# A change to a kernel

A Trainium2 kernel in Tile for eight cores. Each change is traced through the code before it is run; then its result is given, and at the end why.

## The inputs

From the reference program:

~~~python
D_MODEL = 1024
BATCH = 1
SEQ = 512
DEPTH = 2
N_Q_HEADS = 8
N_KV_HEADS = 2
Q_PER_KV = N_Q_HEADS // N_KV_HEADS
HEAD_DIM = 64
WINDOW = 128
ATTN_BLOCK = 128
ATTN_Q_WIDTH = N_Q_HEADS * HEAD_DIM
ATTN_KV_WIDTH = N_KV_HEADS * HEAD_DIM
N_RET_HEADS = 8
RET_KEY_DIM = 32
RET_VAL_DIM = 64
RET_CHUNK = 128
RET_QK_WIDTH = N_RET_HEADS * RET_KEY_DIM
RET_V_WIDTH = N_RET_HEADS * RET_VAL_DIM
D_FF_DENSE = 2816
N_EXPERTS = 8
TOP_K = 2
D_FF_EXPERT = 1408
N_DENSE_LAYERS = (DEPTH + 1) // 2
N_MOE_LAYERS = DEPTH // 2
IN_SIZES = (ATTN_Q_WIDTH, ATTN_KV_WIDTH, ATTN_KV_WIDTH,
            RET_QK_WIDTH, RET_QK_WIDTH, RET_V_WIDTH, RET_V_WIDTH, RET_V_WIDTH,
            2 * D_MODEL)
IN_WIDTH = sum(IN_SIZES)
DEEPNORM_ALPHA = (2 * DEPTH) ** 0.25
DEEPNORM_BETA = (8 * DEPTH) ** -0.25
LN_EPS = 1e-5
GN_EPS = 1e-5
NEG_INF = -1e30
kernel_name = 'hybrid_swa_retention_moe_deepnorm'
~~~

The reference program's inputs, by name, type and shape, before any split over the cores:

~~~text
x: bfloat16 [1, 512, 1024]
ln_emb_g: bfloat16 [1024]
ln_emb_b: bfloat16 [1024]
w_in: bfloat16 [2, 1024, 4864]
b_gate: bfloat16 [2, 2048]
sink_logits: bfloat16 [2, 8]
decay_fwd: bfloat16 [2, 8]
decay_bwd: bfloat16 [2, 8]
w_o_attn: bfloat16 [2, 512, 1024]
w_o_ret: bfloat16 [2, 512, 1024]
w_out: bfloat16 [2, 1024, 1024]
ln1_g: bfloat16 [2, 1024]
ln1_b: bfloat16 [2, 1024]
ffn_w1: bfloat16 [1, 1024, 2816]
ffn_w3: bfloat16 [1, 1024, 2816]
ffn_w2: bfloat16 [1, 2816, 1024]
router_w: bfloat16 [1, 1024, 8]
router_b: bfloat16 [1, 8]
moe_w1: bfloat16 [1, 8, 1024, 1408]
moe_w3: bfloat16 [1, 8, 1024, 1408]
moe_w2: bfloat16 [1, 8, 1408, 1024]
ln2_g: bfloat16 [2, 1024]
ln2_b: bfloat16 [2, 1024]
~~~

## The kernel

This version passes the check below.

~~~python
import math
import ml_dtypes
import numpy as np
from concourse import mybir
import concourse.bass as bass
G8 = [list(range(8))]
A = mybir.AluOpType
F = mybir.ActivationFunctionType
BF = mybir.dt.bfloat16
F32 = mybir.dt.float32
AX = mybir.AxisListType
CORES = ("core_a", "core_b", "hbm")
ALPHA = 4.0 ** 0.25
EPS = 1e-5
def input_shard_spec():
    return {
        "x": (None, CORES, None),
        "sink_logits": (None, CORES),
        "decay_fwd": (None, CORES),
        "decay_bwd": (None, CORES),
        "ffn_w1": (None, None, CORES),
        "ffn_w3": (None, None, CORES),
        "ffn_w2": (None, CORES, None),
        "moe_w1": (None, None, None, CORES),
        "moe_w3": (None, None, None, CORES),
        "moe_w2": (None, None, CORES, None),
    }
def _tables():
    bf = ml_dtypes.bfloat16
    eye = np.eye(128)
    cen = np.zeros((128, 128))
    one64 = np.zeros((128, 128))
    for h in range(2):
        s = slice(64 * h, 64 * h + 64)
        cen[s, s] = np.eye(64) - 1.0 / 64
        one64[s, s] = 1.0 / 64
    onesD = np.full((128, 128), 1.0 / 1024)
    fold = np.zeros((128, 128))
    for p in range(128):
        fold[p, 64 + p % 64] = 1.0
    ahi = np.float32(np.asarray(ALPHA, bf))
    cst = np.concatenate([eye, cen, one64, onesD, fold, ahi * eye, (ALPHA - ahi) * eye], axis=1).astype(bf)
    q = np.arange(128)[:, None]
    kk = np.arange(384)[None, :]
    dist = np.abs(kk - 128 - q)
    ali = np.stack([np.where(dist <= 128, -8.0 * 2.0 ** -(h + 1) * dist, -1e30) for h in range(8)]).astype(bf)
    j = np.arange(128)[:, None]
    u = np.arange(512)[None, :]
    df = u - j
    db = j + 384 - u
    dif = np.concatenate([np.maximum(df, 0), np.maximum(db, 0)], axis=1).astype(np.float16)
    msk = np.concatenate([df >= 0, db > 0], axis=1).astype(bf)
    gsel = np.zeros((128, 1408))
    for e in range(8):
        gsel[e, 176 * e:176 * e + 176] = 1.0
    return cst, ali, dif, msk, gsel.astype(bf)
def kernel(tc, ins, outs):
    nc = tc.nc
    V, S, P, T, SP = nc.vector, nc.scalar, nc.gpsimd, nc.tensor, nc.sync
    out = outs[0]
    pid = nc.partition_id()
    cst_np, ali_np, dif_np, msk_np, gsel_np = _tables()
    cst_d = nc.inline_tensor(cst_np, name="cst_tab")
    ali_d = nc.inline_tensor(ali_np, name="ali_tab")
    dif_d = nc.inline_tensor(dif_np, name="dif_tab")
    gsel_d = nc.inline_tensor(gsel_np[0:8], name="gsel_tab")
    msk_d = nc.inline_tensor(msk_np, name="msk_tab")
    def LD(gate, **kw):
        return after(SP.dma_start(**kw), gate)
    def after(dma, ins_):
        if ins_ is not None:
            tc.add_manual_dep(
                dma.ins, ins_.ins.name,
                mybir.DependencyInfo(mybir.DependencyClass.Sync, mybir.DependencyReason.DATA), reason="load order")
        return dma
    fixed = {"PE": False, "ACT": False}
    last = {}
    def chain(eng, ins_):
        if fixed[eng] and eng in last:
            tc.add_manual_dep(
                ins_.ins, last[eng].ins.name,
                mybir.DependencyInfo(mybir.DependencyClass.NoSync, mybir.DependencyReason.SCHED_ONLY), reason="queue order")
        last[eng] = ins_
        return ins_
    def MM(*a, **kw):
        return chain("PE", T.matmul(*a, **kw))
    def TP(*a):
        return chain("PE", T.transpose(*a))
    def ACT(*a, **kw):
        return chain("ACT", S.activation(*a, **kw))
    def CP(*a):
        return chain("ACT", S.copy(*a))
    def sigmoid(dst, src, tmp, nbias=0.0):
        ACT(tmp, src, F.Exp, bias=nbias, scale=-1.0)
        ACT(tmp, tmp, F.Ln, bias=1.0)
        ACT(dst, tmp, F.Exp, scale=-1.0)
    import contextlib
    with contextlib.ExitStack() as st:
        cp = st.enter_context(tc.sbuf_pool(name="const", bufs=1))
        wp = st.enter_context(tc.sbuf_pool(name="weights", bufs=1))
        ap = st.enter_context(tc.sbuf_pool(name="acts", bufs=1))
        kp = st.enter_context(tc.sbuf_pool(name="work", bufs=1))
        pp = st.enter_context(tc.psum_pool(name="ps", bufs=1))
        def psum(dt=F32, cols=512, tag="b"):
            return pp.tile([128, cols], dt, name=tag, tag=tag, bufs={"b": 5, "g": 2, "z": 1}[tag])
        def hcols(ap, h):
            return ap.rearrange("p (r t) -> p r t", r=8)[:, :, 32 * h:32 * h + 32]
        xin = ap.tile([64, 1024], BF, name="xin")
        SP.dma_start(out=xin[:], in_=ins["x"][0])
        cst = cp.tile([128, 7, 128], BF, name="cst")
        S.dma_start(out=cst[:].rearrange("p a b -> p (a b)"), in_=cst_d[:, :])
        eye, cen, one64, onesD, fold, ahi, alo = [cst[:, i, :] for i in range(7)]
        lnp = cp.tile([128, 10, 8], BF, name="lnp")
        prow = cp.tile([16, 128], BF, name="prow")
        P.dma_start(out=prow[0:8, :], in_=ins["ln_emb_g"].rearrange("(k p) -> k p", k=8))
        P.dma_start(out=prow[8:16, :], in_=ins["ln_emb_b"].rearrange("(k p) -> k p", k=8))
        prow2 = cp.tile([68, 128], BF, name="prow2")
        sc = cp.tile([128, 3, 2], BF, name="sc")
        rbb = cp.tile([64, 8], BF, name="rbb")
        rw = cp.tile([128, 8, 8], BF, name="rw")
        def load_win(l, gate=None):
            w = wp.tile([128, 8, 768], BF, name=f"win{l}")
            src = ins["w_in"][l]
            def sect(a, b, s):
                return src[:, a:b].rearrange("(k p) (s c) -> p k s c", k=8, s=s)
            LD(gate, out=w[:, :, 0:64], in_=src[:, bass.ds(pid * 64, 64)].rearrange("(k p) c -> p k c", k=8))
            s2 = src[:, 768:1280].rearrange("(k p) (s c) -> p k s c", k=8, s=2)
            for s in range(2):
                LD(gate, out=w[:, :, 128 * s + 64:128 * s + 96],
                             in_=src[:, bass.ds(pid * 32 + (768 + 256 * s), 32)].rearrange("(k p) c -> p k c", k=8))
            for s in range(2):
                LD(gate, out=w[:, :, 128 + 128 * s:192 + 128 * s],
                             in_=src[:, bass.ds((pid // 4) * 64 + (512 + 128 * s), 64)].rearrange("(k p) c -> p k c", k=8))
            for s in range(3):
                LD(gate, out=w[:, :, 320 + 64 * s:384 + 64 * s],
                             in_=src[:, bass.ds(pid * 64 + (1280 + 512 * s), 64)].rearrange("(k p) c -> p k c", k=8))
            return w
        def load_wgate(l, w, gate):
            src = ins["w_in"][l]
            for s in range(2):
                LD(gate, out=w[:, :, 512 + 128 * s:640 + 128 * s],
                             in_=src[:, bass.ds(pid * 128 + (2816 + 1024 * s), 128)].rearrange("(k p) c -> p k c", k=8))
        win0 = load_win(0)
        for i, nm in enumerate(("ln1_g", "ln1_b", "ln2_g", "ln2_b")):
            SP.dma_start(out=prow2[16 * i:16 * i + 16, :], in_=ins[nm].rearrange("l (k p) -> (l k) p", k=8))
        SP.dma_start(out=prow2[64:68, :], in_=ins["b_gate"].rearrange("l (s c) -> (l s) c", s=2)[:, bass.ds(pid * 128, 128)])
        for i, nm in enumerate(("sink_logits", "decay_fwd", "decay_bwd")):
            SP.dma_start(out=sc[:, i, :], in_=ins[nm].rearrange("a b -> (a b)").partition_broadcast(128))
        SP.dma_start(out=rbb[:], in_=ins["router_b"].rearrange("a b -> (a b)").partition_broadcast(64))
        SP.dma_start(out=rw[:], in_=ins["router_w"][0].rearrange("(k p) e -> p k e", k=8))
        S.preload_act_table_set("natural_log_exp_and_others")
        def lnexp(gi, bi, eng=V):
            lnx = kp.tile([128, 2, 8, 32], BF, name="lnx", bufs=2)
            eng.tensor_copy(lnx[:, 0, :, :], lnp[:, gi, :].unsqueeze(2).to_broadcast([128, 8, 32]))
            eng.tensor_copy(lnx[:, 1, :, :], lnp[:, bi, :].unsqueeze(2).to_broadcast([128, 8, 32]))
            return lnx
        def ln(zb, lnx, name, res):
            def wt(nm, dt=BF, shape=(128, 8, 32)):
                return kp.tile(list(shape), dt, name=nm, bufs=2)
            xo = ap.tile([128, 8, 32], BF, name=name)
            st1 = psum()
            for k in range(8):
                MM(st1[:, 0:32], lhsT=onesD, rhs=zb[:, k, :], start=(k == 0), stop=(k == 7))
            zc = wt("zc")
            V.tensor_tensor(zc[:], zb[:], st1[:, 0:32].unsqueeze(1).to_broadcast([128, 8, 32]), A.subtract)
            sq = wt("sq")
            V.tensor_tensor(sq[:], zc[:], zc[:], A.mult)
            zg = wt("zg")
            V.tensor_tensor(zg[:], zc[:], lnx[:, 0, :, :], A.mult)
            yield
            st2 = psum()
            for k in range(8):
                MM(st2[:, 0:32], lhsT=onesD, rhs=sq[:, k, :], start=(k == 0), stop=(k == 7))
            lv = wt("lv", F32, (128, 32))
            ACT(lv[:], st2[:, 0:32], F.Ln, bias=EPS)
            rs = wt("rs", BF, (128, 32))
            ACT(rs[:], lv[:], F.Exp, scale=-0.5)
            xn = wt("xn")
            V.tensor_tensor(xn[:], zg[:], rs[:].unsqueeze(1).to_broadcast([128, 8, 32]), A.mult)
            V.tensor_tensor(xo[:], xn[:], lnx[:, 1, :, :], A.add)
            res.append(xo)
        def drain(g):
            for _ in g:
                pass
        def residual(pz, xs):
            for i, a in enumerate((ahi, alo)):
                MM(pz, lhsT=a, rhs=xs[:].rearrange("p k t -> p (k t)"), start=(i == 0), stop=False)
        def warm(n):
            ps = psum()
            for _ in range(n):
                MM(ps[:], lhsT=eye, rhs=cst[:, 0:4, :].rearrange("p a b -> p (a b)"), start=True, stop=True)
        def exchange(dst, src, how, pat):
            with tc.collective(replica_groups=G8, shared_outs=[dst], sems=1) as cc:
                (rv,) = cc.sems
                inc = cc.remote_dma_broadcast_einops(dst, src, remote_sem=rv, **{how: pat})
                trig = cc.last_trigger
                cc.wait_inc(rv, inc, acquire=[dst])
            return trig
        def gather_x(xs, h):
            xt = ap.tile([128, 8, 256], BF, name=f"xT{h}")
            trig = exchange(xt[:], xs[:].rearrange("p k t -> p (k t)"), "repeat", "R p f -> S p R f")
            return xt[:].rearrange("p r (k t) -> p r k t", k=8), trig
        def mixer(l, xT, xs, win, wo, wout, bg, mid=None):
            def proj(ps, cs, h, rows=128):
                for k in range(8):
                    MM(hcols(ps[0:rows, :], h), lhsT=win[:, k, cs], rhs=xh[h][:, :, k, :], start=(k == 0), stop=(k == 7))
            fixed["PE"] = fixed["ACT"] = True
            xh = [xT[0]()]
            pq = [psum(), psum()]
            pg, pgt0 = psum(tag="g"), psum(tag="g")
            GATE = [slice(512, 640), slice(640, 768)]
            for ti in range(2):
                proj(pq[ti], slice(128 * ti, 128 * ti + 96), 0, 96)
            next(bg, None)
            proj(pg, slice(384, 512), 0)
            next(bg, None)
            proj(pgt0, GATE[0], 0)
            drain(bg)
            xh.append(xT[1]())
            qk = []
            for ti in range(2):
                proj(pq[ti], slice(128 * ti, 128 * ti + 96), 1, 96)
                t = ap.tile([96, 512], BF, name=f"qk{ti}")
                (CP if ti else V.tensor_copy)(t[:], pq[ti][0:96, :])
                qk.append(t)
            qT, kT = qk
            proj(pg, slice(384, 512), 1)
            tg = kp.tile([128, 512], F32, name="th", bufs=2)
            sigmoid(tg[:], pg[:], tg[:])
            af, ab, rsc = [], [], []
            for J in range(4):
                ps = psum()
                MM(ps[:], lhsT=kT[64:96, 128 * J:128 * J + 128], rhs=qT[64:96, :], start=True, stop=True)
                rsc.append(ps)
            for J in range(4):
                a = ap.tile([128, 512], BF, name=f"af{J}", tag=f"t{J}")
                V.tensor_tensor(a[:, 128 * J:], rsc[J][:, 128 * J:], dec[l][:, 0:512 - 128 * J], A.mult)
                b = ap.tile([128, 512], BF, name=f"ab{J}", tag=f"t{J + 4}")
                w = 128 * (J + 1)
                V.tensor_tensor(b[:, 0:w], rsc[J][:, 0:w], dec[l][:, 512 + 384 - 128 * J:512 + 384 - 128 * J + w], A.mult)
                af.append(a)
                ab.append(b)
            pv = psum()
            for tt in range(4):
                for k in range(8):
                    for r in range(2):
                        for h in range(2):
                            o = 64 * r + 32 * h
                            MM(pv[o:o + 32, 128 * tt:128 * tt + 128], lhsT=xh[h][:, 2 * tt + r, k, :], rhs=win[:, k, 256:384], start=(k == 0), stop=(k == 7), tile_position=(0, o))
            v = ap.tile([128, 4, 128], BF, name="v")
            CP(v[:].rearrange("p a b -> p (a b)"), pv[:])
            gs = ap.tile([128, 8, 2, 64], BF, name="gs", tag="xin")
            def gate_sig(pgt, gi):
                t = kp.tile([128, 512], F32, name="th", bufs=2)
                sigmoid(gs[:, :, gi, :], pgt[:].rearrange("p (s t) -> p s t", s=8), t[:].rearrange("p (s t) -> p s t", s=8), nbg[:, 2 * l + gi:2 * l + gi + 1])
            proj(pgt0, GATE[0], 1)
            asc = []
            for n in range(4):
                k0, k1 = max(0, n - 1), min(3, n + 1)
                w = 128 * (k1 - k0 + 1)
                ps = psum()
                o = 128 * (k0 - (n - 1))
                MM(ps[:, 0:w], lhsT=eye, rhs=ali[:, o:o + w], start=True, stop=False)
                MM(ps[:, 0:w], lhsT=qT[0:64, 128 * n:128 * n + 128], rhs=kT[0:64, 128 * k0:128 * k0 + w], start=False, stop=True)
                asc.append((ps, k0, w))
            mx = kp.tile([128, 4], F32, name="mx")
            for n in range(4):
                V.reduce_max(mx[:, n:n + 1], asc[n][0][:, 0:asc[n][2]], AX.X)
            nm = kp.tile([128, 4], F32, name="nm")
            V.tensor_scalar(nm[:], mx[:], -0.125, nsk[:, l:l + 1], A.mult, A.min)
            sg = ap.tile([128, 512], BF, name="sg")
            V.tensor_tensor(sg[:], tg[:], pg[:], A.mult)
            gate_sig(pgt0, 0)
            py = psum()
            for i in range(4):
                MM(py[0:64, 128 * i:512], lhsT=v[:, i, 64:128], rhs=af[i][:, 128 * i:512], start=(i == 0), stop=(i == 3))
                J = 3 - i
                MM(py[64:128, 0:128 * (J + 1)], lhsT=v[:, J, 64:128], rhs=ab[J][:, 0:128 * (J + 1)], start=(i == 0), stop=(i == 3))
            yb = kp.tile([128, 512], BF, name="yb")
            sq = kp.tile([128, 512], BF, name="ysq")
            lv = kp.tile([128, 512], F32, name="ylv", tag="th", bufs=2)
            rs = kp.tile([128, 512], BF, name="yrs")
            gsg = kp.tile([128, 512], BF, name="gsg")
            yn = kp.tile([128, 512], BF, name="yn")
            hs = ap.tile([128, 512], BF, name="hs")
            C2 = [slice(0, 256), slice(256, 512)]
            for c in C2:
                CP(yb[:, c], py[:, c])
            pgt1 = psum(tag="g")
            proj(pgt1, GATE[1], 0)
            pc = psum()
            for c in C2:
                MM(pc[:, c], lhsT=cen, rhs=yb[:, c], start=True, stop=True)
            for c in C2:
                ACT(sq[:, c], pc[:, c], F.Square)
            proj(pgt1, GATE[1], 1)
            pvv = psum()
            for c in C2:
                MM(pvv[:, c], lhsT=one64, rhs=sq[:, c], start=True, stop=True)
            den = kp.tile([128, 4], F32, name="den")
            p = kp.tile([128, 4, 384], BF, name="p", tag="p")
            for n in range(4):
                ps, k0, w = asc[n]
                ACT(p[:, n, 0:w], ps[:, 0:w], F.Exp, bias=nm[:, n:n + 1], scale=0.125, accum_out=den[:, n:n + 1])
            es = kp.tile([128, 4], F32, name="es")
            ACT(es[:], nm[:], F.Exp, bias=sk[:, l:l + 1])
            for c in C2:
                ACT(lv[:, c], pvv[:, c], F.Ln, bias=EPS)
                ACT(rs[:, c], lv[:, c], F.Exp, scale=-0.5)
            warm(4)
            dn = kp.tile([128, 4], F32, name="dn")
            V.tensor_tensor(dn[:], den[:], es[:], A.add)
            rd = kp.tile([128, 4], F32, name="rd")
            V.reciprocal(rd[:], dn[:])
            pn = kp.tile([128, 4, 384], BF, name="pn")
            for n in range(4):
                w = asc[n][2]
                V.tensor_scalar(pn[:, n, 0:w], p[:, n, 0:w], rd[:, n:n + 1], None, A.mult)
            pT = []
            for half in range(2):
                pt = psum(BF, 1024)
                c0 = 0
                t = kp.tile([128, 640], BF, name=f"pTs{half}")
                for n in (2 * half, 2 * half + 1):
                    _, k0, w = asc[n]
                    pT.append((t, c0, k0, w // 128))
                    for c in range(w // 128):
                        TP(pt[:, c0:c0 + 128], pn[:, n, 128 * c:128 * c + 128], eye)
                        c0 += 128
                V.tensor_copy(t[:], pt[:, 0:640])
            for c in C2:
                V.tensor_tensor(gsg[:, c], rs[:, c], sg[:, c], A.mult)
                V.tensor_tensor(yn[:, c], pc[:, c], gsg[:, c], A.mult)
            po = psum()
            for n in range(4):
                t, c0, k0, nb = pT[n]
                for c in range(nb):
                    MM(po[0:64, 128 * n:128 * n + 128], lhsT=v[:, k0 + c, 0:64], rhs=t[:, c0 + 128 * c:c0 + 128 * c + 128], start=(c == 0), stop=(c == nb - 1))
            CP(hs[0:64, :], po[0:64, :])
            pf = psum()
            for c in C2:
                MM(pf[:, c], lhsT=fold, rhs=yn[:, c], start=True, stop=True)
                V.tensor_copy(hs[64:128, c], pf[64:128, c])
            hr = ap.tile([128, 8, 64], BF, name="hr")
            exchange(hr[:], hs[:].rearrange("p (s t) -> p s t", s=8), "rearrange", "R p S f -> S p R f")
            gate_sig(pgt1, 1)
            grec = ap.tile([128, 8, 128], BF, name="grec")
            first = exchange(grec[:], gs[:].rearrange("p s g t -> p s (g t)"), "rearrange", "R p S f -> S p R f")
            warm(5)
            if mid is not None:
                mid()
            grv = grec[:].rearrange("p r (g t) -> p r g t", g=2)
            lnx = lnexp(2 + l, 4 + l)
            pz = psum(tag="z")
            zv = pz[:].rearrange("p (d t) -> p d t", d=8)
            for h in range(2):
                for i, a in enumerate((ahi, alo)):
                    MM(zv[:, :, 32 * h:32 * h + 32], lhsT=a, rhs=xs[h][:], start=(h == 0 and i == 0), stop=False)
            mg = [kp.tile([128, 4, 64], BF, name=f"mg{i}") for i in range(2)]
            u1 = kp.tile([128, 8, 64], BF, name="u1")
            u2 = kp.tile([128, 8, 64], BF, name="u2")
            for half in range(2):
                ds = slice(4 * half, 4 * half + 4)
                pa, pr = psum(), psum()
                for d in range(4 * half, 4 * half + 4):
                    cs = slice(64 * (d % 4), 64 * (d % 4) + 64)
                    for i in range(8):
                        MM(pa[:, cs], lhsT=wo[0:64, i, 128 * d:128 * d + 128], rhs=hr[0:64, i, :], start=(i == 0), stop=(i == 7))
                        MM(pr[:, cs], lhsT=wo[64:128, i, 128 * d:128 * d + 128], rhs=hr[64:128, i, :], start=(i == 0), stop=(i == 7))
                V.tensor_tensor(u1[:, ds, :], pa[:, 0:256].rearrange("p (d t) -> p d t", d=4), grv[:, ds, 0, :], A.mult)
                V.tensor_tensor(u2[:, ds, :], pr[:, 0:256].rearrange("p (d t) -> p d t", d=4), grv[:, ds, 1, :], A.mult)
                V.tensor_tensor(mg[half][:], u1[:, ds, :], u2[:, ds, :], A.add)
            for k in range(8):
                for d in range(8):
                    MM(pz[:, 64 * d:64 * d + 64], lhsT=wout[:, k, 128 * d:128 * d + 128], rhs=mg[k // 4][:, k % 4, :], start=False, stop=(k == 7 and d == 7))
            def tail(h):
                zb = kp.tile([128, 8, 32], BF, name="zb", bufs=2)
                (CP if h == 0 else V.tensor_copy)(zb[:], zv[:, :, 32 * h:32 * h + 32])
                yield
                yield from ln(zb, lnx, f"xm{h}", xo)
            xo = []
            t0, t1 = tail(0), tail(1)
            next(t0)
            next(t1)
            warm(2)
            next(t0)
            next(t1)
            warm(3)
            drain(t0)
            xT0 = gather_x(xo[0], 0)
            drain(t1)
            xT1 = gather_x(xo[1], 1)
            warm(5)
            return xo, [xT0[0], xT1[0]], first, xT1[1]
        def ffn(up, n, rows, w2, xs, gi, bi, fill, sent):
            lnx = lnexp(gi, bi)
            xo = []
            def down(h, hid, bg):
                yrs = []
                for q in range(2):
                    ys = ap.tile([128, 8, 4, 32], BF, name=f"ys{q}")
                    g = 4 if n < 4 else 2
                    for d0 in range(0, 4, g):
                        pss = [psum() for _ in range(g)]
                        for part in ((0, n - 1), (n - 1, n)):
                            for i in range(g):
                                d = 4 * q + d0 + i
                                for k in range(*part):
                                    r = rows(k)
                                    MM(pss[i][:, 0:256], lhsT=w2[0:r, k, 128 * d:128 * d + 128], rhs=hid[k][0:r, :], start=(k == 0), stop=(k == n - 1))
                        for i in range(g):
                            (CP if i % 2 else V.tensor_copy)(ys[:, :, d0 + i, :], pss[i][:, 0:256].rearrange("p (s t) -> p s t", s=8))
                        next(bg, None)
                    yr = ap.tile([128, 8, 128], BF, name=f"yr{q}")
                    sent(h, q, exchange(yr[:], ys[:].rearrange("p s d t -> p s (d t)"), "rearrange", "R p S f -> S p R f"))
                    yrs.append(yr)
                return yrs
            def finish(h, yrs, last_half):
                pz = psum(tag="z")
                residual(pz[:, 0:256], xs[h])
                for q in range(2):
                    for r in range(8):
                        MM(pz[:, 128 * q:128 * q + 128], lhsT=eye, rhs=yrs[q][:, r, :], start=False, stop=(q == 1 and r == 7))
                zb = kp.tile([128, 8, 32], BF, name="zb", bufs=2)
                CP(zb[:].rearrange("p d t -> p (d t)"), pz[:, 0:256])
                yield
                yield from ln(zb, lnx, f"xa{h}", xo)
                yield from fill(h, xo[h])
            fixed["PE"] = fixed["ACT"] = True
            none = iter(())
            hid = [up(0, none), None]
            head = up(1, none, start=True)
            y0 = down(0, hid[0], none)
            bg = finish(0, y0, False)
            hid[1] = up(1, bg, head=head)
            y1 = down(1, hid[1], bg)
            drain(bg)
            return xo, finish(1, y1, True)
        def glu(ps, r, name, extra=None):
            pa, pb = ps[0:r, 0:256], ps[0:r, 256:512]
            t = kp.tile([128, 256], F32, name="tu", bufs=2)
            sigmoid(t[0:r, :], pa, t[0:r, :])
            u = kp.tile([128, 256], BF, name="glu_u", bufs=2)
            V.tensor_tensor(u[0:r, :], t[0:r, :], pa, A.mult)
            h = ap.tile([128, 256], BF, name=name, tag=f"t{name[3:]}" if name[:3] == "h0_" else name)
            if extra is None:
                V.tensor_tensor(h[0:r, :], u[0:r, :], pb, A.mult)
            else:
                u2 = kp.tile([128, 256], BF, name="glu_v", bufs=2)
                V.tensor_tensor(u2[0:r, :], u[0:r, :], pb, A.mult)
                V.tensor_tensor(h[0:r, :], u2[0:r, :], extra, A.mult)
            return h
        def upper(xT, w1, w3, n, rows, lead, gate=None):
            def mm(ps, h, j, w):
                r = rows(j)
                for k in range(8):
                    MM(ps[0:r, 256 * w:256 * w + 256], lhsT=(w1, w3)[w][:, k, 128 * j:128 * j + r], rhs=xT[h][:, :, k, :], start=(k == 0), stop=(k == 7))
            def act(ps, h, j):
                ex = None
                if gate is not None:
                    pG = psum()
                    gate(pG, h, j)
                    ex = pG[:, 0:256]
                return glu(ps, rows(j), f"h{h}_{j}", ex)
            def up(h, bg, start=False, head=None):
                if start:
                    ps = psum()
                    mm(ps, h, 0, 0)
                    mm(ps, h, 0, 1)
                    return ps
                lag = 0 if gate is None else (2 if h == 0 else 1)
                out_, wait = [], []
                for j in range(n):
                    if j == 0 and head is not None:
                        ps = head
                    else:
                        ps = psum()
                        mm(ps, h, j, 0)
                        if j > lead:
                            next(bg, None)
                        mm(ps, h, j, 1)
                    if j >= lead:
                        next(bg, None)
                    wait.append((ps, h, j))
                    if len(wait) > lag:
                        out_.append(act(*wait.pop(0)))
                while wait:
                    out_.append(act(*wait.pop(0)))
                return out_
            return up
        def wo_tiles():
            big = wp.tile([128, 16, 1024], BF, name="wob", tag="wob")
            return big[:, 0:8, :], big[:, 8:16, :]
        def load_wo(l, gate, wo, wout, parts=(0, 1, 2, 3)):
            for i, nm in enumerate(("w_o_attn", "w_o_ret")):
                if i in parts:
                    LD(gate, out=wo[64 * i:64 * i + 64, :, :], in_=ins[nm][l].rearrange("(h p) n -> p h n", p=64))
            for i in range(2):
                if 2 + i in parts:
                    LD(gate, out=wout[:, 4 * i:4 * i + 4, :], in_=ins["w_out"][l, 512 * i:512 * i + 512, :].rearrange("(k p) n -> p k n", p=128))
        pp1 = psum(BF, 1024)
        TP(pp1[:, 0:16], prow[:], eye[0:16, 0:16])
        V.tensor_copy(lnp[:, 0:2, :].rearrange("p a k -> p (a k)"), pp1[:, 0:16])
        pe = psum(BF, 1024)
        for k in range(8):
            TP(pe[:, 64 * k:64 * k + 64], xin[:, 128 * k:128 * k + 128], eye[0:64, 0:64])
        lnx0 = lnexp(0, 1, P)
        xs, lns = [], []
        for h in range(2):
            z0 = kp.tile([128, 8, 32], BF, name="zb", bufs=2)
            (CP if h else V.tensor_copy)(z0[:], pe[:, 0:512].rearrange("p (k t) -> p k t", k=8)[:, :, 32 * h:32 * h + 32])
            lns.append(ln(z0, lnx0, f"xa{h}", xs))
        next(lns[0])
        next(lns[1])
        drain(lns[0])
        xT0, ge = gather_x(xs[0], 0)
        dif = wp.tile([128, 1024], mybir.dt.float16, name="dif", tag="f1")
        LD(ge, out=dif[:], in_=dif_d[:, :])
        msk = wp.tile([128, 1024], BF, name="msk", tag="f3")
        LD(ge, out=msk[:], in_=msk_d[:, :])
        ali = cp.tile([128, 384], BF, name="ali")
        LD(ge, out=ali[:], in_=ali_d[bass.ds(pid, 1), :, :].rearrange("a q k -> (a q) k"))
        drain(lns[1])
        xT1, g0 = gather_x(xs[1], 1)
        warm(6)
        load_wgate(0, win0, g0)
        pp2 = psum(BF, 1024)
        TP(pp2[:, 0:68], prow2[:], eye[0:68, 0:68])
        V.tensor_copy(lnp[:, 2:10, :].rearrange("p a k -> p (a k)"), pp2[:, 0:64])
        nbg = cp.tile([128, 4], F32, name="nbg")
        V.tensor_scalar(nbg[:], pp2[:, 64:68], -1.0, None, A.mult)
        sk = cp.tile([128, 2], F32, name="sk")
        V.tensor_copy(sk[:], sc[:, 0, :])
        nsk = cp.tile([128, 2], F32, name="nsk")
        V.tensor_scalar(nsk[:], sc[:, 0, :], -1.0, None, A.mult)
        rb = cp.tile([64, 8], F32, name="rb")
        V.tensor_copy(rb[:], rbb[:])
        dv = cp.tile([128, 4], F32, name="dv")
        V.tensor_copy(dv[:], sc[:, 1:3, :].rearrange("p a b -> p (a b)"))
        nd = cp.tile([128, 4], F32, name="nd")
        V.tensor_scalar(nd[:], dv[:], -1.0, None, A.mult)
        na = cp.tile([128, 4], F32, name="na")
        V.tensor_tensor(na[:], dv[:], nd[:], A.min)
        en = cp.tile([128, 4], F32, name="en")
        ACT(en[:], na[:], F.Exp)
        l1 = cp.tile([128, 4], F32, name="l1")
        ACT(l1[:], en[:], F.Ln, bias=1.0)
        mn = cp.tile([128, 4], F32, name="mn")
        V.tensor_scalar(mn[:], dv[:], 0.0, None, A.min)
        lg = cp.tile([128, 4], F32, name="lg")
        V.tensor_tensor(lg[:], mn[:], l1[:], A.subtract)
        dec = []
        wo, wout = wo_tiles()
        load_wo(0, g0, wo, wout)
        lnc = cp.tile([128, 1], F32, name="lnc")
        V.memset(lnc[:], -0.5 * math.log(32.0))
        def make_dec(l):
            d = cp.tile([128, 1024], BF, name=f"dec{l}")
            for dr in range(2):
                cs = slice(512 * dr, 512 * dr + 512)
                e = kp.tile([128, 512], BF, name="dtmp", tag="yb")
                ACT(e[:], dif[:, cs], F.Exp, bias=lnc[:], scale=lg[:, 2 * dr + l:2 * dr + l + 1])
                V.tensor_tensor(d[:, cs], e[:], msk[:, cs], A.mult)
            dec.append(d)
        make_dec(0)
        xs, xT, gh, g1 = mixer(0, [lambda: xT0, lambda: xT1], xs, win0, wo, wout, iter(()), lambda: make_dec(1))
        f1 = wp.tile([128, 8, 352], BF, name="f1")
        LD(gh, out=f1[:], in_=ins["ffn_w1"][0].rearrange("(k p) n -> p k n", k=8))
        f3 = wp.tile([128, 8, 352], BF, name="f3")
        LD(gh, out=f3[:], in_=ins["ffn_w3"][0].rearrange("(k p) n -> p k n", k=8))
        f2 = wp.tile([128, 3, 1024], BF, name="f2")
        LD(gh, out=f2[:, 0:2, :], in_=ins["ffn_w2"][0, 0:256, :].rearrange("(k p) n -> p k n", p=128))
        LD(gh, out=f2[0:96, 2, :], in_=ins["ffn_w2"][0, 256:352, :])
        m13 = wp.tile([128, 2, 8, 1408], BF, name="m13", tag="m1w")
        def load_m13(e, gate):
            for w in range(2):
                LD(gate, out=m13[:, w, :, 176 * e:176 * e + 176], in_=ins[f"moe_w{2 * w + 1}"][0, e].rearrange("(k p) n -> p k n", k=8))
        win1 = load_win(1, g1)
        wo1, wout1 = wo_tiles()
        load_wo(1, g1, wo1, wout1, (0,))
        def frows(j):
            return 128 if j < 2 else 96
        nxt = {}
        def fill0(h, x):
            nxt[h] = gather_x(x, h)
            yield
        def sent0(h, q, trig):
            if (h, q) == (0, 1):
                load_wgate(1, win1, trig)
                load_wo(1, trig, wo1, wout1, (1,))
        xs, rest = ffn(upper(xT, f1, f3, 3, frows, 1), 3, frows, f2, xs, 6, 8, fill0, sent0)
        def second():
            g2 = nxt[1][1]
            load_wo(1, g2, wo1, wout1, (2, 3))
            load_m13(0, g2)
            load_m13(1, g2)
            return nxt[1][0]
        xs, xT, gh, g3 = mixer(1, [lambda: nxt[0][0], second], xs, win1, wo1, wout1, rest)
        gsel = kp.tile([8, 1408], BF, name="gsel", tag="p")
        LD(gh, out=gsel[:], in_=gsel_d[:, :])
        load_m13(2, gh)
        load_m13(3, gh)
        pl = psum()
        for h in range(2):
            for k in range(8):
                MM(pl[32 * h:32 * h + 32, 0:8], lhsT=xs[h][:, k, :], rhs=rw[:, k, :], start=(k == 0), stop=(k == 7), tile_position=(0, 32 * h))
        lo = kp.tile([64, 8], F32, name="lo")
        V.tensor_tensor(lo[:], pl[0:64, 0:8], rb[:], A.add)
        m8 = kp.tile([64, 8], F32, name="m8")
        V.max(m8[:], lo[:])
        nm1 = kp.tile([64, 1], F32, name="nm1")
        V.tensor_scalar(nm1[:], m8[:, 0:1], -1.0, None, A.mult)
        e2 = kp.tile([64, 1], F32, name="e2")
        ACT(e2[:], m8[:, 1:2], F.Exp, bias=nm1[:])
        ee = kp.tile([64, 8], F32, name="ee")
        ACT(ee[:], lo[:], F.Exp, bias=nm1[:])
        den = kp.tile([64, 1], F32, name="den2")
        V.tensor_scalar(den[:], e2[:], 1.0, None, A.add)
        rd = kp.tile([64, 1], F32, name="rd2")
        V.reciprocal(rd[:], den[:])
        sel = kp.tile([64, 8], F32, name="sel")
        V.tensor_scalar(sel[:], lo[:], m8[:, 1:2], rd[:], A.is_ge, A.mult)
        gt = kp.tile([64, 8], BF, name="gt")
        V.tensor_tensor(gt[:], sel[:], ee[:], A.mult)
        gall = ap.tile([8, 8, 64], BF, name="gall")
        pt = psum(BF, 1024)
        TP(pt[0:8, 0:64], gt[:], eye[0:64, 0:64])
        gT = kp.tile([8, 64], BF, name="gT")
        V.tensor_copy(gT[:], pt[0:8, 0:64])
        g3 = exchange(gall[:], gT[:], "repeat", "R p f -> S p R f")
        def gate(pG, h, j):
            MM(pG[:, 0:256], lhsT=gsel[:, 128 * j:128 * j + 128], rhs=gall[:, :, 32 * h:32 * h + 32], start=True, stop=True)
        for e in range(4, 8):
            load_m13(e, g3)
        m2w = wp.tile([128, 11, 1024], BF, name="m2w", tag="wob")
        src = ins["moe_w2"][0].rearrange("e f n -> (e f) n").rearrange("(k p) n -> p k n", p=128)
        for k in range(0, 11, 2):
            LD(g3, out=m2w[:, k:min(k + 2, 11), :], in_=src[:, k:min(k + 2, 11), :])
        def fill1(h, x):
            yield from output(h, x)
        oalls = []
        def output(h, x):
            if not oalls:
                while not nxt.get("up_done"):
                    yield
                oalls.append(wp.tile([32, 2, 8, 1024], BF, name="oall", tag="m1w"))
            po = psum(BF, 1024)
            for k in range(8):
                TP(po[0:32, 128 * k:128 * k + 128], x[:, k, :], eye)
            xo = ap.tile([32, 1024], BF, name=f"xo{h}")
            CP(xo[:, 0:512], po[0:32, 0:512])
            V.tensor_copy(xo[:, 512:1024], po[0:32, 512:1024])
            yield
            dst = oalls[0][:, h, :, :]
            exchange(dst, xo[:], "repeat", "R p f -> S p R f")
            SP.dma_start(out=out[0].rearrange("(r h t) n -> h t r n", h=2, t=32)[h], in_=dst)
        def sent1(h, q, trig):
            pass
        mup = upper(xT, m13[:, 0, :, :], m13[:, 1, :, :], 11, lambda j: 128, 2, gate)
        def up1(h, bg, **kw):
            r = mup(h, bg, **kw)
            if h == 1 and "head" in kw:
                nxt["up_done"] = True
            return r
        xs, rest = ffn(up1, 11, lambda k: 128, m2w, xs, 7, 9, fill1, sent1)
        drain(rest)
~~~

## The check

Each version is built for the chip and then run in the instruction-level simulator with its race detector on. The run must end, and the outputs must be finite and agree with the reference within bounds. A version can fail by a data race, a semaphore race, a deadlock, NaN or inf, wrong values, a read of memory that it has not written, or a refusal by the build. The simulator fills memory that was never written with NaN and refuses most reads of bytes that still belong to an earlier tile. Tile gives a tile its slot at its first write; tiles of one tag take their slots in the order in which the code first writes them, while other ready work may be reordered; a deadlock over slots is found when the kernel is built.

## Change 1, to the kernel above

~~~diff
--- before.py
+++ after.py
@@ -39,7 +39,7 @@
     for p in range(128):
         fold[p, 64 + p % 64] = 1.0
     ahi = np.float32(np.asarray(ALPHA, bf))
-    cst = np.concatenate([eye, cen, one64, onesD, fold, ahi * eye, (ALPHA - ahi) * eye], axis=1).astype(bf)
+    cst = np.concatenate([eye, onesD, cen, one64, fold, ahi * eye, (ALPHA - ahi) * eye], axis=1).astype(bf)
     q = np.arange(128)[:, None]
     kk = np.arange(384)[None, :]
     dist = np.abs(kk - 128 - q)
@@ -63,7 +63,7 @@
     cst_d = nc.inline_tensor(cst_np, name="cst_tab")
     ali_d = nc.inline_tensor(ali_np, name="ali_tab")
     dif_d = nc.inline_tensor(dif_np, name="dif_tab")
-    gsel_d = nc.inline_tensor(gsel_np[0:8], name="gsel_tab")
+    gsel_d = nc.inline_tensor(gsel_np, name="gsel_tab")
     msk_d = nc.inline_tensor(msk_np, name="msk_tab")
     def LD(gate, **kw):
         return after(SP.dma_start(**kw), gate)
@@ -73,7 +73,7 @@
                 dma.ins, ins_.ins.name,
                 mybir.DependencyInfo(mybir.DependencyClass.Sync, mybir.DependencyReason.DATA), reason="load order")
         return dma
-    fixed = {"PE": False, "ACT": False}
+    fixed = {"PE": False, "ACT": False, "V": False}
     last = {}
     def chain(eng, ins_):
         if fixed[eng] and eng in last:
@@ -90,6 +90,8 @@
         return chain("ACT", S.activation(*a, **kw))
     def CP(*a):
         return chain("ACT", S.copy(*a))
+    def TT(*a):
+        return chain("V", V.tensor_tensor(*a))
     def sigmoid(dst, src, tmp, nbias=0.0):
         ACT(tmp, src, F.Exp, bias=nbias, scale=-1.0)
         ACT(tmp, tmp, F.Ln, bias=1.0)
@@ -108,8 +110,9 @@
         xin = ap.tile([64, 1024], BF, name="xin")
         SP.dma_start(out=xin[:], in_=ins["x"][0])
         cst = cp.tile([128, 7, 128], BF, name="cst")
-        S.dma_start(out=cst[:].rearrange("p a b -> p (a b)"), in_=cst_d[:, :])
-        eye, cen, one64, onesD, fold, ahi, alo = [cst[:, i, :] for i in range(7)]
+        S.dma_start(out=cst[:, 0:2, :].rearrange("p a b -> p (a b)"), in_=cst_d[:, 0:256])
+        S.dma_start(out=cst[:, 2:7, :].rearrange("p a b -> p (a b)"), in_=cst_d[:, 256:896])
+        eye, onesD, cen, one64, fold, ahi, alo = [cst[:, i, :] for i in range(7)]
         lnp = cp.tile([128, 10, 8], BF, name="lnp")
         prow = cp.tile([16, 128], BF, name="prow")
         P.dma_start(out=prow[0:8, :], in_=ins["ln_emb_g"].rearrange("(k p) -> k p", k=8))
@@ -118,7 +121,7 @@
         sc = cp.tile([128, 3, 2], BF, name="sc")
         rbb = cp.tile([64, 8], BF, name="rbb")
         rw = cp.tile([128, 8, 8], BF, name="rw")
-        def load_win(l, gate=None):
+        def load_win(l, gate=None, late=False):
             w = wp.tile([128, 8, 768], BF, name=f"win{l}")
             src = ins["w_in"][l]
             def sect(a, b, s):
@@ -131,23 +134,30 @@
             for s in range(2):
                 LD(gate, out=w[:, :, 128 + 128 * s:192 + 128 * s],
                              in_=src[:, bass.ds((pid // 4) * 64 + (512 + 128 * s), 64)].rearrange("(k p) c -> p k c", k=8))
-            for s in range(3):
+            load_wret(l, w, gate, range(1 if late else 3))
+            return w
+        def load_wret(l, w, gate, parts):
+            src = ins["w_in"][l]
+            for s in parts:
                 LD(gate, out=w[:, :, 320 + 64 * s:384 + 64 * s],
                              in_=src[:, bass.ds(pid * 64 + (1280 + 512 * s), 64)].rearrange("(k p) c -> p k c", k=8))
-            return w
         def load_wgate(l, w, gate):
             src = ins["w_in"][l]
             for s in range(2):
                 LD(gate, out=w[:, :, 512 + 128 * s:640 + 128 * s],
                              in_=src[:, bass.ds(pid * 128 + (2816 + 1024 * s), 128)].rearrange("(k p) c -> p k c", k=8))
-        win0 = load_win(0)
+        win0 = load_win(0, late=True)
+        dif = wp.tile([128, 1024], mybir.dt.float16, name="dif", tag="f1")
+        SP.dma_start(out=dif[:], in_=dif_d[:, :])
+        msk = wp.tile([128, 1024], BF, name="msk", tag="f3")
+        SP.dma_start(out=msk[:], in_=msk_d[:, :])
+        ali = cp.tile([128, 384], BF, name="ali")
+        SP.dma_start(out=ali[:], in_=ali_d[bass.ds(pid, 1), :, :].rearrange("a q k -> (a q) k"))
         for i, nm in enumerate(("ln1_g", "ln1_b", "ln2_g", "ln2_b")):
             SP.dma_start(out=prow2[16 * i:16 * i + 16, :], in_=ins[nm].rearrange("l (k p) -> (l k) p", k=8))
         SP.dma_start(out=prow2[64:68, :], in_=ins["b_gate"].rearrange("l (s c) -> (l s) c", s=2)[:, bass.ds(pid * 128, 128)])
         for i, nm in enumerate(("sink_logits", "decay_fwd", "decay_bwd")):
             SP.dma_start(out=sc[:, i, :], in_=ins[nm].rearrange("a b -> (a b)").partition_broadcast(128))
-        SP.dma_start(out=rbb[:], in_=ins["router_b"].rearrange("a b -> (a b)").partition_broadcast(64))
-        SP.dma_start(out=rw[:], in_=ins["router_w"][0].rearrange("(k p) e -> p k e", k=8))
         S.preload_act_table_set("natural_log_exp_and_others")
         def lnexp(gi, bi, eng=V):
             lnx = kp.tile([128, 2, 8, 32], BF, name="lnx", bufs=2)
@@ -162,11 +172,11 @@
             for k in range(8):
                 MM(st1[:, 0:32], lhsT=onesD, rhs=zb[:, k, :], start=(k == 0), stop=(k == 7))
             zc = wt("zc")
-            V.tensor_tensor(zc[:], zb[:], st1[:, 0:32].unsqueeze(1).to_broadcast([128, 8, 32]), A.subtract)
+            TT(zc[:], zb[:], st1[:, 0:32].unsqueeze(1).to_broadcast([128, 8, 32]), A.subtract)
             sq = wt("sq")
-            V.tensor_tensor(sq[:], zc[:], zc[:], A.mult)
+            TT(sq[:], zc[:], zc[:], A.mult)
             zg = wt("zg")
-            V.tensor_tensor(zg[:], zc[:], lnx[:, 0, :, :], A.mult)
+            TT(zg[:], zc[:], lnx[:, 0, :, :], A.mult)
             yield
             st2 = psum()
             for k in range(8):
@@ -176,8 +186,8 @@
             rs = wt("rs", BF, (128, 32))
             ACT(rs[:], lv[:], F.Exp, scale=-0.5)
             xn = wt("xn")
-            V.tensor_tensor(xn[:], zg[:], rs[:].unsqueeze(1).to_broadcast([128, 8, 32]), A.mult)
-            V.tensor_tensor(xo[:], xn[:], lnx[:, 1, :, :], A.add)
+            TT(xn[:], zg[:], rs[:].unsqueeze(1).to_broadcast([128, 8, 32]), A.mult)
+            TT(xo[:], xn[:], lnx[:, 1, :, :], A.add)
             res.append(xo)
         def drain(g):
             for _ in g:
@@ -212,9 +222,12 @@
             for ti in range(2):
                 proj(pq[ti], slice(128 * ti, 128 * ti + 96), 0, 96)
             next(bg, None)
-            proj(pg, slice(384, 512), 0)
-            next(bg, None)
-            proj(pgt0, GATE[0], 0)
+            if l:
+                proj(pg, slice(384, 512), 0)
+                next(bg, None)
+                proj(pgt0, GATE[0], 0)
+            else:
+                warm(4)
             drain(bg)
             xh.append(xT[1]())
             qk = []
@@ -224,9 +237,6 @@
                 (CP if ti else V.tensor_copy)(t[:], pq[ti][0:96, :])
                 qk.append(t)
             qT, kT = qk
-            proj(pg, slice(384, 512), 1)
-            tg = kp.tile([128, 512], F32, name="th", bufs=2)
-            sigmoid(tg[:], pg[:], tg[:])
             af, ab, rsc = [], [], []
             for J in range(4):
                 ps = psum()
@@ -253,7 +263,16 @@
             def gate_sig(pgt, gi):
                 t = kp.tile([128, 512], F32, name="th", bufs=2)
                 sigmoid(gs[:, :, gi, :], pgt[:].rearrange("p (s t) -> p s t", s=8), t[:].rearrange("p (s t) -> p s t", s=8), nbg[:, 2 * l + gi:2 * l + gi + 1])
-            proj(pgt0, GATE[0], 1)
+            for h in range(l, 2):
+                proj(pg, slice(384, 512), h)
+            tg = kp.tile([128, 512], F32, name="th", bufs=2)
+            if l:
+                sigmoid(tg[:], pg[:], tg[:])
+            py = psum()
+            for i in range(4):
+                MM(py[0:64, 128 * i:512], lhsT=v[:, i, 64:128], rhs=af[i][:, 128 * i:512], start=(i == 0), stop=(i == 3))
+                J = 3 - i
+                MM(py[64:128, 0:128 * (J + 1)], lhsT=v[:, J, 64:128], rhs=ab[J][:, 0:128 * (J + 1)], start=(i == 0), stop=(i == 3))
             asc = []
             for n in range(4):
                 k0, k1 = max(0, n - 1), min(3, n + 1)
@@ -269,13 +288,6 @@
             nm = kp.tile([128, 4], F32, name="nm")
             V.tensor_scalar(nm[:], mx[:], -0.125, nsk[:, l:l + 1], A.mult, A.min)
             sg = ap.tile([128, 512], BF, name="sg")
-            V.tensor_tensor(sg[:], tg[:], pg[:], A.mult)
-            gate_sig(pgt0, 0)
-            py = psum()
-            for i in range(4):
-                MM(py[0:64, 128 * i:512], lhsT=v[:, i, 64:128], rhs=af[i][:, 128 * i:512], start=(i == 0), stop=(i == 3))
-                J = 3 - i
-                MM(py[64:128, 0:128 * (J + 1)], lhsT=v[:, J, 64:128], rhs=ab[J][:, 0:128 * (J + 1)], start=(i == 0), stop=(i == 3))
             yb = kp.tile([128, 512], BF, name="yb")
             sq = kp.tile([128, 512], BF, name="ysq")
             lv = kp.tile([128, 512], F32, name="ylv", tag="th", bufs=2)
@@ -286,14 +298,15 @@
             C2 = [slice(0, 256), slice(256, 512)]
             for c in C2:
                 CP(yb[:, c], py[:, c])
-            pgt1 = psum(tag="g")
-            proj(pgt1, GATE[1], 0)
             pc = psum()
             for c in C2:
                 MM(pc[:, c], lhsT=cen, rhs=yb[:, c], start=True, stop=True)
             for c in C2:
                 ACT(sq[:, c], pc[:, c], F.Square)
-            proj(pgt1, GATE[1], 1)
+            if not l:
+                sigmoid(tg[:], pg[:], tg[:])
+            V.tensor_tensor(sg[:], tg[:], pg[:], A.mult)
+            proj(pgt0, GATE[0], l)
             pvv = psum()
             for c in C2:
                 MM(pvv[:, c], lhsT=one64, rhs=sq[:, c], start=True, stop=True)
@@ -307,7 +320,12 @@
             for c in C2:
                 ACT(lv[:, c], pvv[:, c], F.Ln, bias=EPS)
                 ACT(rs[:, c], lv[:, c], F.Exp, scale=-0.5)
-            warm(4)
+            gate_sig(pgt0, 0)
+            if not l:
+                proj(pgt0, GATE[0], 1)
+            pgt1 = psum(tag="g")
+            for h in range(2):
+                proj(pgt1, GATE[1], h)
             dn = kp.tile([128, 4], F32, name="dn")
             V.tensor_tensor(dn[:], den[:], es[:], A.add)
             rd = kp.tile([128, 4], F32, name="rd")
@@ -379,6 +397,7 @@
                 yield
                 yield from ln(zb, lnx, f"xm{h}", xo)
             xo = []
+            fixed["V"] = True
             t0, t1 = tail(0), tail(1)
             next(t0)
             next(t1)
@@ -390,7 +409,8 @@
             xT0 = gather_x(xo[0], 0)
             drain(t1)
             xT1 = gather_x(xo[1], 1)
-            warm(5)
+            fixed["V"] = False
+            warm(8)
             return xo, [xT0[0], xT1[0]], first, xT1[1]
         def ffn(up, n, rows, w2, xs, gi, bi, fill, sent):
             lnx = lnexp(gi, bi)
@@ -399,7 +419,7 @@
                 yrs = []
                 for q in range(2):
                     ys = ap.tile([128, 8, 4, 32], BF, name=f"ys{q}")
-                    g = 4 if n < 4 else 2
+                    g = 4 if n < 4 and h == 1 and q == 0 else 2
                     for d0 in range(0, 4, g):
                         pss = [psum() for _ in range(g)]
                         for part in ((0, n - 1), (n - 1, n)):
@@ -416,6 +436,8 @@
                     yrs.append(yr)
                 return yrs
             def finish(h, yrs, last_half):
+                if last_half and n > 4:
+                    warm(5)
                 pz = psum(tag="z")
                 residual(pz[:, 0:256], xs[h])
                 for q in range(2):
@@ -479,11 +501,13 @@
                         if j > lead:
                             next(bg, None)
                         mm(ps, h, j, 1)
-                    if j >= lead:
+                    wait.append((ps, h, j))
+                    if j > lead:
                         next(bg, None)
-                    wait.append((ps, h, j))
                     if len(wait) > lag:
                         out_.append(act(*wait.pop(0)))
+                    if j == lead:
+                        next(bg, None)
                 while wait:
                     out_.append(act(*wait.pop(0)))
                 return out_
@@ -514,16 +538,13 @@
         next(lns[1])
         drain(lns[0])
         xT0, ge = gather_x(xs[0], 0)
-        dif = wp.tile([128, 1024], mybir.dt.float16, name="dif", tag="f1")
-        LD(ge, out=dif[:], in_=dif_d[:, :])
-        msk = wp.tile([128, 1024], BF, name="msk", tag="f3")
-        LD(ge, out=msk[:], in_=msk_d[:, :])
-        ali = cp.tile([128, 384], BF, name="ali")
-        LD(ge, out=ali[:], in_=ali_d[bass.ds(pid, 1), :, :].rearrange("a q k -> (a q) k"))
+        load_wret(0, win0, ge, (1, 2))
         drain(lns[1])
         xT1, g0 = gather_x(xs[1], 1)
         warm(6)
         load_wgate(0, win0, g0)
+        LD(g0, out=rbb[:], in_=ins["router_b"].rearrange("a b -> (a b)").partition_broadcast(64))
+        LD(g0, out=rw[:], in_=ins["router_w"][0].rearrange("(k p) e -> p k e", k=8))
         pp2 = psum(BF, 1024)
         TP(pp2[:, 0:68], prow2[:], eye[0:68, 0:68])
         V.tensor_copy(lnp[:, 2:10, :].rearrange("p a k -> p (a k)"), pp2[:, 0:64])
@@ -596,7 +617,7 @@
             load_m13(1, g2)
             return nxt[1][0]
         xs, xT, gh, g3 = mixer(1, [lambda: nxt[0][0], second], xs, win1, wo1, wout1, rest)
-        gsel = kp.tile([8, 1408], BF, name="gsel", tag="p")
+        gsel = kp.tile([128, 1408], BF, name="gsel", tag="p")
         LD(gh, out=gsel[:], in_=gsel_d[:, :])
         load_m13(2, gh)
         load_m13(3, gh)
@@ -604,6 +625,7 @@
         for h in range(2):
             for k in range(8):
                 MM(pl[32 * h:32 * h + 32, 0:8], lhsT=xs[h][:, k, :], rhs=rw[:, k, :], start=(k == 0), stop=(k == 7), tile_position=(0, 32 * h))
+        warm(4)
         lo = kp.tile([64, 8], F32, name="lo")
         V.tensor_tensor(lo[:], pl[0:64, 0:8], rb[:], A.add)
         m8 = kp.tile([64, 8], F32, name="m8")
@@ -622,12 +644,13 @@
         V.tensor_scalar(sel[:], lo[:], m8[:, 1:2], rd[:], A.is_ge, A.mult)
         gt = kp.tile([64, 8], BF, name="gt")
         V.tensor_tensor(gt[:], sel[:], ee[:], A.mult)
-        gall = ap.tile([8, 8, 64], BF, name="gall")
+        gall = ap.tile([128, 8, 64], BF, name="gall")
+        V.memset(gall[:], 0.0)
         pt = psum(BF, 1024)
         TP(pt[0:8, 0:64], gt[:], eye[0:64, 0:64])
         gT = kp.tile([8, 64], BF, name="gT")
         V.tensor_copy(gT[:], pt[0:8, 0:64])
-        g3 = exchange(gall[:], gT[:], "repeat", "R p f -> S p R f")
+        g3 = exchange(gall[0:8, :, :], gT[:], "repeat", "R p f -> S p R f")
         def gate(pG, h, j):
             MM(pG[:, 0:256], lhsT=gsel[:, 128 * j:128 * j + 128], rhs=gall[:, :, 32 * h:32 * h + 32], start=True, stop=True)
         for e in range(4, 8):
~~~

### Trace

1. The hunks in order.
- `_tables`: cst column order becomes eye, onesD, cen, one64, fold, ahi, alo.
- gsel table: 128 rows instead of 8.
- `fixed`/`TT`: a third queue chain, for Vector.
- cst load split into columns 0:256 and 256:896.
- `load_win(late)`/`load_wret`: win0 columns 384:512 move behind `ge`.
- dif, msk and ali loaded early without a gate; rbb and rw moved behind `g0`.
- `ln`: its five Vector operations go through `TT`.
- `mixer`: the pg, pgt0 and pgt1 projections (tag g, 2 banks), py, the sigmoids (tag th, 2 slots) and the warms move, with branches on `l`.
- tails: `fixed["V"]` on and off; `warm(8)`.
- `down`: g is 4 only for h=1, q=0 in the dense layer. `finish`: `warm(5)` in the MoE layer.
- `upper`: order of `act` against `next(bg)`.
- gsel and gall get 128 partitions; gall is memset; `exchange` writes `gall[0:8]`; `warm(4)` after the router matmuls.

2. Constants. The unpack is `eye, onesD, cen, one64, fold, ahi, alo`, the same order as the concatenate. Widths 256 + 640 = 896 = 7·128. The early transposes and the statistics use only slices 0 and 1, in the first load; `warm` reads slices 0:4, which the two loads cover. Names and bytes agree.

3. win0. `load_win(0, late=True)` runs `range(1)`, so it writes 320:384. `load_wret(0, win0, ge, (1, 2))` writes 384:448 and 448:512. The first reader of 384:512 is `proj(pg, slice(384, 512), h)`, traced later than that load. The v projection reads 256:384, loaded at once. win1 uses `late=False` and gets all three parts. The rb copy from rbb, and the rw matmuls, also come after their loads. dif and msk are the first tiles of tags f1 and f3, so no earlier tile holds those slots. No unwritten weight.

4. Mixer 0, tag b. Is there a slot cycle? pq takes 2 and `warm(4)` takes 1; rsc J=0 reads qT and kT, so the copies of pq have freed its 2 by then. rsc J=0..3 take 4, and pv follows as the fifth, with the warm finished. py's matmuls wait for af and ab, hence for all rsc reads, so rsc is free before asc 0. py plus asc 0..3 make 5, with pv freed by `CP(v…)`. pc needs py released by `CP(yb…)`, queued earlier on ACT. pvv is a sixth live tile beside pc and four asc; it needs an asc freed by `ACT(p[:, n, 0:w]…)`. ACT's order is sq, the tg sigmoid for l=0, p, es, lv; none of those before lv needs pvv. No cycle.

5. Tags th and g. First writes on th for l=0 run tg, lv, t of gate 0, t of gate 1. t of gate 0 needs tg or lv released: tg by `V.tensor_tensor(sg[:], tg[:], pg[:], A.mult)`, which needs only tg and pg, lv by its reads into rs, queued earlier on ACT. pgt1 needs pg, released by that same `sg` line, or pgt0 released. This does not block.

6. Is every column of pg and pgt0 written before its sigmoid? `hcols(ap, h)` selects columns 32h to 32h+32 of each 64-column group, so one call of `proj` fills half of the 512 columns: h=0 fills 0:32, 64:96, …, 448:480; h=1 fills 32:64, …, 480:512.
- pg, l=0: `for h in range(l, 2)` gives h=0 and 1, then the sigmoid. Complete.
- pg, l=1: h=0 in the early branch, h=1 here. Complete.
- pgt0, l=1: `proj(pgt0, GATE[0], 0)` in the early branch, then `proj(pgt0, GATE[0], l)` with h=1, then `gate_sig(pgt0, 0)`. Complete.
- pgt0, l=0: the early branch takes `else: warm(4)`, so nothing is written there. `proj(pgt0, GATE[0], l)` writes h=0. Next comes `gate_sig(pgt0, 0)`, and only after it `if not l: proj(pgt0, GATE[0], 1)`.

7. Following that to the read. `gate_sig` runs `sigmoid(gs[:, :, gi, :], pgt[:].rearrange("p (s t) -> p s t", s=8), …)`, whose first `ACT(tmp, src, F.Exp, …)` takes all 8×64 columns. Of these, 256 columns per partition have no writer before the read. Tile takes dependencies from the traced order: the h=1 matmuls become a write after this read and are held behind it, so no schedule can supply the values in time.

8. What do those bytes hold? pg and pgt0 of layer 0 are the first two tiles of tag g, which has two banks of its own; setup and every `warm` use tag b. So pgt0's bank has never been written outside the h=0 columns. The Trainium skill's PSUM page says a start matmul clears status bits over the bank and leaves unwritten bytes as they were, so the h=0 matmuls do not fill the rest. The simulator's fill there is NaN. Exp, Ln and Exp would carry it into `gs[:, :, 0, 32:64]`, then through the exchange into grec and u1. The failure begins at the read.

9. Remaining places. `TT` order in the tails is zc, sq, zg of half 0, the same of half 1, then xn and xo of each; zc, sq and zg have two buffers, so nothing closes on itself. In `down`, 2 or 4 banks of tag b beside one head tile fit in 5. In `upper`, the MoE layer holds at most three ps plus one pG. `finish`'s `warm` takes one bank and frees it.

10. gall: the memset covers 128 partitions and the exchange then writes `gall[0:8]`, named in `shared_outs`. How the collective holds peers until the memset ends is inside the builder, not in the printed lines; the local order is memset, then exchange. gsel fits the p slot (1408 of 1536 columns), and rows 8 to 127 are zero against zero. That matmul is sound.

11. Weighing. Slots, chains and operands give no build failure in the printed lines. The gate sigmoid of layer 0 reads half of a PSUM bank before its matmuls, on every schedule and on every core. NaN further on would be the consequence of the same read. The forecast is a read of never-written memory at `gate_sig(pgt0, 0)` in the first mixer.

Verdict before the run: it reads memory that it has not written, or goes out of bounds (chance of passing: 3 in 100).

### Result

The version read memory that it had not written, or went out of bounds.

~~~text
concourse.bass_interp.WorkerFailure: Worker process crashed during simulation: 1 (exit code 1), 2 (exit code 1), 3 (exit code 1), 4 (exit code 1), 5 (exit code 1), 6 (exit code 1), 7 (exit code 1), 8 (exit code 1)
Worker 1 raised RuntimeError: Attempt to read data for psum tensor g_300 (id: 12) accessed memory that's partially uninitialized
(The other workers' errors are in this exception's `raised`, and on stderr.)
~~~

## Trying a fix

Steps 6 to 8 hold. The message's `g_300` is a psum tensor of tag g, very likely layer 0's `pgt0`; "partially uninitialized" fits its 256 unwritten columns of 512, and workers 1 to 8 all crash. The h=1 projection must precede `gate_sig(pgt0, 0)`.

~~~diff
--- before.py
+++ after.py
@@ -321,7 +321,7 @@
                 ACT(lv[:, c], pvv[:, c], F.Ln, bias=EPS)
                 ACT(rs[:, c], lv[:, c], F.Exp, scale=-0.5)
-            gate_sig(pgt0, 0)
             if not l:
                 proj(pgt0, GATE[0], 1)
+            gate_sig(pgt0, 0)
             pgt1 = psum(tag="g")
             for h in range(2):
~~~

Both halves of `pgt0` now precede its sigmoid in both layers; `pg` and `pgt1` already had both. The moved matmuls need only `win0` and `xh[1]`, and no new tile appears, so tag g stays at two banks and tag b at five. `pgt1` still waits only for `pg`, released by the `sg` product, or `pgt0` to be released. The residual risk is a fault that the early crash hid: the `gall` memset beside the exchange, or the new Vector order. Chance of passing: 88 in 100.

The patched version passed the check.

The run confirms the order of `pgt0`'s two projections and its sigmoid in the simulator; the patched version was not run on a chip. The patch cures the fault: the whole-tile read now has a writer for every column. It gives up no part of the change and no overlap that was sound. Layer 1's order is untouched, and no other printed tile needs the same mending. The `gall` memset and the Vector order passed with it, though no run tested either alone.

## Why change 1 failed

The rule that decides is the check's refusal of a read of unwritten memory, taken with the traced order: Tile holds a write traced after a read behind that read. Before the change both `proj` calls on `pgt0` preceded `gate_sig` in both layers.

A chip would be harmed too: the PSUM page says bytes a matmul does not write keep their old data, so stale values would become half of the gate (not run).

The trace in hindsight. Steps 6 and 7 decided it; step 8 rightly places the tile on a bank never written before. Step 9 is incomplete, not false. `upper` itself holds at most "three ps plus one pG" in the MoE layer: that many with h=0, where the lag is 2 and `head` is made only after `up(0, none)` returns, and two ps plus one pG with h=1, where the lag is 1. With h=1 the background `finish` also takes tag b tiles for `st1` and `st2` while `upper` runs, which the step left out; `po` comes only after `up_done` is set, in `down`. Step 10 left the peers' order against the memset to the builder, unsettled. The patched version, which keeps both places, passed the check.

To carry over. When projections that fill one PSUM tile by column halves are moved under a branch on the layer, list for each branch value which halves are written before the first whole-tile read.
